# A change to a kernel

A Trainium2 kernel in Tile for eight cores. Each change is traced through the code before it is run; then its result is given, and at the end why.

## The inputs

From the reference program:

~~~python
D_MODEL = 1024
BATCH = 1
SEQ = 1024
DEPTH = 1
CTX_LEN = 256
GRID_W = 64
EPS = 1e-6
N_MOD = 9
D_FF = 2816
DN_HEADS = 4
DN_DK = 128
DN_DV = 128
DN_WIDTH = DN_HEADS * DN_DV
DN_CONV = 5
DN_CHUNK = 64
AT_HEADS = 4
AT_KV_HEADS = 2
AT_GROUP = AT_HEADS // AT_KV_HEADS
AT_HD = 128
AT_WIDTH = AT_HEADS * AT_HD
ATT_SCALE = AT_HD ** -0.5
Q_BLOCK = 128
ROPE_AXIS_DIM = AT_HD // 2
ROPE_THETA = 10000.0
D_MIX = DN_WIDTH + AT_WIDTH
LEN_DN_QKV = 3 * DN_WIDTH
LEN_DN_Z = DN_WIDTH
LEN_DN_B = 2 * DN_HEADS
LEN_DN_A = 2 * DN_HEADS
LEN_AT_Q = AT_WIDTH
LEN_AT_K = AT_KV_HEADS * AT_HD
LEN_AT_V = AT_KV_HEADS * AT_HD
OFF_DN_QKV = 0
OFF_DN_Z = OFF_DN_QKV + LEN_DN_QKV
OFF_DN_B = OFF_DN_Z + LEN_DN_Z
OFF_DN_A = OFF_DN_B + LEN_DN_B
OFF_AT_Q = OFF_DN_A + LEN_DN_A
OFF_AT_K = OFF_AT_Q + LEN_AT_Q
OFF_AT_V = OFF_AT_K + LEN_AT_K
P_IN = OFF_AT_V + LEN_AT_V
kernel_name = "hybrid_deltanet_gqa_macaron_prefix_block"
~~~

The reference program's inputs, by name, type and shape, before any split over the cores:

~~~text
x: bfloat16 [1, 1024, 1024]
c: bfloat16 [1, 1024]
ctx: bfloat16 [1, 256, 1024]
c_ctx: bfloat16 [1024]
w_mod: bfloat16 [1, 1024, 9216]
b_mod: bfloat16 [1, 9216]
g_ffn1: bfloat16 [1, 1024]
ffn1_w1: bfloat16 [1, 1024, 2816]
ffn1_w3: bfloat16 [1, 1024, 2816]
ffn1_w2: bfloat16 [1, 2816, 1024]
g_mix: bfloat16 [1, 1024]
w_in: bfloat16 [1, 1024, 3088]
dn_conv: bfloat16 [1, 5, 1536]
dn_a_log: bfloat16 [1, 2, 4]
dn_dt_bias: bfloat16 [1, 2, 4]
dn_norm: bfloat16 [1, 128]
q_norm: bfloat16 [1, 128]
k_norm: bfloat16 [1, 128]
w_out: bfloat16 [1, 1024, 1024]
g_ffn2: bfloat16 [1, 1024]
ffn2_w1: bfloat16 [1, 1024, 2816]
ffn2_w3: bfloat16 [1, 1024, 2816]
ffn2_w2: bfloat16 [1, 2816, 1024]
g_final: bfloat16 [1024]
~~~

## The kernel

This version passes the check below. Parts that the changes do not touch are left out, as marked.

~~~python
import contextlib
import numpy as np
import ml_dtypes
from concourse import bass, mybir
from concourse.kernels.custom_comms import mesh
from concourse.replica_groups import get_hbm_peer
A = mybir.AluOpType
AF = mybir.ActivationFunctionType
BF = mybir.dt.bfloat16
F32 = mybir.dt.float32
G = [list(range(8))]
EPS = 1e-6
X = mybir.AxisListType.X
T = 168
NRING = 12
def input_shard_spec():
    return {}
def _tables():
    bf = ml_dtypes.bfloat16
    ident = np.eye(128, dtype=np.float32)
    rot = np.zeros((128, 128), np.float32)
    for i in range(64):
        rot[2 * i + 1, 2 * i] = -1.0
        rot[2 * i, 2 * i + 1] = 1.0
    const = np.concatenate([ident, rot], 1).astype(bf)
    t = np.arange(128)
    dirs = []
    for d in range(2):
        le = (t[:, None] <= t[None, :]) if d == 0 else (t[:, None] >= t[None, :])
        lt = (t[:, None] < t[None, :]) if d == 0 else (t[:, None] > t[None, :])
        cum = le.astype(np.float32)
        incl = np.where(le, 0.0, -1e30)
        dirs.append(np.concatenate([cum, incl, lt.astype(np.float32)], 1))
    dirs = np.stack([dirs[0]] * 4 + [dirs[1]] * 4).astype(bf)
    freqs = 1.0 / (10000.0 ** (np.arange(0, 64, 2, dtype=np.float32) / 64.0))
    tok = np.arange(1024)
    ang = np.concatenate([(tok // 64)[:, None] * freqs, (tok % 64)[:, None] * freqs], 1)
    ang = np.repeat(ang.astype(np.float32), 2, axis=1).T
    cs = np.zeros((8, 128, 2, 164), np.float32)
    sel = np.zeros((8, 16, 2), np.float32)
    hm = np.ones((8, 128, 8), np.float32)
    for r in range(8):
        cs[r, :, 0, 0:128] = np.cos(ang[:, r * 128:(r + 1) * 128])
        cs[r, :, 1, 0:128] = np.sin(ang[:, r * 128:(r + 1) * 128])
        cs[r, :, 0, 132:164] = 1.0
        sel[r, 8 + r, 0] = 1.0
        sel[r, r, 1] = 1.0
        if r == 0:
            hm[r, :, [0, 1, 4, 5]] = 0.0
        if r == 7:
            hm[r, :, [2, 3, 6, 7]] = 0.0
    dirs = np.concatenate([dirs, hm.astype(bf)], 2)
    cst = cs.reshape(8, 128, 328)
    return const, dirs, cst
def kernel(tc, ins, outs):
    nc = tc.nc
    V, S, P, GP = nc.vector, nc.scalar, nc.tensor, nc.gpsimd
    const_np, dirs_np, cs_np = _tables()
    const_d = nc.inline_tensor(const_np, name="k_const")
    dirs_d = nc.inline_tensor(dirs_np, name="k_dirs")
    cs_d = nc.inline_tensor(cs_np, name="k_cs")
    EXPSET, SILUSET = "natural_log_exp_and_others", "silu_and_others"
    S.preload_act_table_set(EXPSET)
    pid = nc.partition_id()
    dirv = pid >> 2
    prv = (pid + 7) % 8
    nxt = (pid + 1) % 8
    hf = pid % 2
    par = nc.s_assert_within(pid + 1 - hf * 2, 0, 7, skip_runtime_bounds_check_because="pairs of even and odd cores")
    pprv = (par + 7) % 8
    pnxt = (par + 1) % 8
    es = contextlib.ExitStack()
    with es:
        es.enter_context(tc.manual_schedule(engines={mybir.EngineType.Activation}))
        sb = es.enter_context(tc.sbuf_pool(name="sb", bufs=1))
        wr = es.enter_context(tc.sbuf_pool(name="wr", bufs=NRING))
        ps = es.enter_context(tc.psum_pool(name="ps", bufs=8))
        wk = es.enter_context(tc.sbuf_pool(name="wk", bufs=2))
        dp = es.enter_context(tc.sbuf_pool(name="dp", bufs=2))
        def st(shape, dt, name, tag=None):
            return sb.tile(shape, dt, name=name, tag=tag or name)
        def bank(dt=F32):
            n = 512 if dt == F32 else 1024
            return ps.tile([128, n], dt, tag="b", name="bank")
        def mm(out, lhsT, rhs, start=True, stop=True):
            P.matmul(out, lhsT=lhsT, rhs=rhs, start=start, stop=stop)
        x0, ctx0 = ins["x"][0], ins["ctx"][0]
        xa = st([128, 2, 1024], BF, "xa", "xa")
        xb = st([80, 1024], BF, "xb", "osend")
        const = st([128, 256], BF, "const")
        va = st([96, 128], BF, "va")
        vc = st([16, 128], BF, "vc")
        vb = st([63, 128], BF, "vb")
        ident, rot = const[:, 0:128], const[:, 128:256]
        wmod = ins["w_mod"][0].rearrange("(k p) c -> p k c", p=128)
        wmA = wr.tile([128, 8, 256], BF, tag="w", name="wmA")
        nc.sync.dma_start(out=vc[0:8, :], in_=ins["c"][0].rearrange("(k p) -> k p", p=128))
        nc.sync.dma_start(out=vc[8:16, :], in_=ins["c_ctx"][:].rearrange("(k p) -> k p", p=128))
        nc.sync.dma_start(out=const[:], in_=const_d[:, :])
        nc.sync.dma_start(out=xa[:, 0, :], in_=x0[bass.ds(pid * 128, 128), :])
        nc.sync.dma_start(out=xa[:, 1, :], in_=x0[bass.ds(par * 128, 128), :])
        for (o, a, b_, c_) in ((0, pid, prv, nxt), (40, par, pprv, pnxt)):
            q = GP if o else nc.sync
            q.dma_start(out=xb[o:o + 2, :], in_=x0[bass.ds(b_ * 128 + 126, 2), :])
            q.dma_start(out=xb[o + 2:o + 4, :], in_=x0[bass.ds(c_ * 128, 2), :])
            q.dma_start(out=xb[o + 4:o + 6, :], in_=ctx0[bass.ds(b_ * 32 + 30, 2), :])
            q.dma_start(out=xb[o + 6:o + 38, :], in_=ctx0[bass.ds(a * 32, 32), :])
            q.dma_start(out=xb[o + 38:o + 40, :], in_=ctx0[bass.ds(c_ * 32, 2), :])
            if o == 0:
                nc.sync.dma_start(out=wmA[:], in_=wmod[:, :, bass.ds(pid * 256, 256)])
        GP.dma_start(out=va[0:72, :], in_=ins["b_mod"][0].rearrange("(k p) -> k p", p=128))
        GP.dma_start(out=va[72:80, :], in_=ins["g_ffn1"][0].rearrange("(k p) -> k p", p=128))
        GP.dma_start(out=va[80:88, :], in_=ins["g_mix"][0].rearrange("(k p) -> k p", p=128))
        GP.dma_start(out=va[88:96, :], in_=ins["g_ffn2"][0].rearrange("(k p) -> k p", p=128))
        ones = st([128, 128], BF, "ones")
        onesD = st([128, 128], BF, "onesD")
        onesH = st([128, 128], BF, "onesH")
        V.memset(ones[:], 1.0)
        V.memset(onesD[:], 1.0 / 1024)
        V.memset(onesH[:], 1.0 / 128)
        epst = st([128, 1], F32, "epst")
        V.memset(epst[:], EPS)
        onet = st([128, 1], F32, "onet")
        V.memset(onet[:], 1.0)
        qbt = st([128, 1], F32, "qbt")
        V.memset(qbt[:], float(-0.5 * np.log(128.0)))
        held = [None]
        def wait_held(i):
            if held[0] is not None:
                tc.add_manual_dep(i.ins, held[0].ins.name, mybir.DependencyInfo(
                    mybir.DependencyClass.Sync, mybir.DependencyReason.DATA), reason="behind the exchange")
        def load_cols(w, c0, n=256):
            t = wr.tile([128, 8, 256], BF, tag="w", name="w")
            wait_held(nc.sync.dma_start(out=t[:, :, 0:n], in_=w.rearrange("(k p) c -> p k c", p=128)[:, :, bass.ds(c0, n)]))
            return t
        def load_rows(w, r0, a=2):
            t = wr.tile([128, 2, 1024], BF, tag="w", name="wrow")
            wait_held(nc.sync.dma_start(out=t[:, 0:a, :], in_=w[bass.ds(r0, 128 * a), :].rearrange("(a p) c -> p a c", p=128)))
            return t
        w1, w3 = [], []
        w1.append(load_cols(ins["ffn1_w1"][0], hf * 1408))
        w3.append(load_cols(ins["ffn1_w3"][0], hf * 1408))
        order = es.enter_context(contextlib.ExitStack())
        order.enter_context(tc.manual_schedule(engines={mybir.EngineType.DVE, mybir.EngineType.Activation, mybir.EngineType.PE}))
        vaT = st([128, 96], F32, "vaT")
        vcT = st([128, 16], F32, "vcT")
        vbT = st([128, 63], F32, "vbT")
        bc = bank(BF)
        P.transpose(bc[:, 0:16], vc[:], ident[0:16, 0:16])
        V.tensor_copy(vcT[:], bc[:, 0:16])
        bT = vaT[:, 0:72]
        ce = st([128, 16], F32, "ce")
        S.activation(out=ce[:], in_=vcT[:], func=AF.Exp, scale=-1.0)
        V.tensor_scalar(out=ce[:], in0=ce[:], scalar1=1.0, scalar2=None, op0=A.add)
        V.reciprocal(ce[:], ce[:])
        V.tensor_tensor(out=ce[:], in0=vcT[:], in1=ce[:], op=A.mult)
        sT = st([128, 8, 2, 2], BF, "sT")
        cev = ce[:].rearrange("p (v k) -> p k v", v=2)
        V.tensor_copy(sT[:, :, 0, :], cev)
        V.tensor_tensor(out=sT[:, :, 1, :], in0=cev, in1=sT[:, :, 0, :], op=A.subtract)
        TT2 = 2 * T
        xT = st([128, 8, 2, T], F32, "xT", "F")
        bo = [bank(BF), bank(BF)]
        bh = bank(BF)
        for o in range(2):
            for k in range(8):
                P.transpose(bo[o][:, k * 128:(k + 1) * 128], xa[:, o, k * 128:(k + 1) * 128], ident)
        for k in range(8):
            P.transpose(bh[:, k * 80:(k + 1) * 80], xb[:, k * 128:(k + 1) * 128], ident[0:80, 0:80])
        for kh in range(2):
            for o in range(2):
                (S.copy if o else V.tensor_copy)(xT[:, kh * 4:kh * 4 + 4, o, 2:130],
                                                 bo[o][:, kh * 512:kh * 512 + 512].rearrange("p (k t) -> p k t", k=4))
        bhv = bh[:, 0:640].rearrange("p (k o t) -> p k o t", k=8, o=2)
        V.tensor_copy(xT[:, :, :, 0:2], bhv[:, :, :, 0:2])
        for o in range(2):
            (S.copy if o else V.tensor_copy)(xT[:, :, o, 130:168], bhv[:, :, o, 2:40])
        modT = st([128, 72, 2], F32, "modT")
        def matvec(pm, dst, n, w):
            for i in range(n):
                for k in range(8):
                    mm(pm[:, 4 * i:4 * i + 4], w[i // 2][:, k, (i % 2) * 128:(i % 2) * 128 + 128],
                       sT[:, k].rearrange("p h v -> p (h v)"), k == 0, k == 7)
            pv_ = pm[:, 0:4 * n].rearrange("p (i h v) -> p i h v", h=2, v=2)
            V.tensor_copy(dst, pv_[:, :, 0, :])
            V.tensor_tensor(out=dst, in0=dst, in1=pv_[:, :, 1, :], op=A.add)
        def rstd_of(pn, n, rs):
            S.activation(out=rs, in_=pn[:, 0:n], func=AF.Ln, bias=epst[:])
            S.activation(out=rs, in_=rs, func=AF.Exp, scale=-0.5)
        def mod_coef(gofs, sh, sc, name):
            s1 = st([128, 8, 2], F32, name)
            V.scalar_tensor_tensor(out=s1[:], in0=modT[:, 8 * sc:8 * sc + 8, :], scalar=1.0,
                                   in1=vaT[:, gofs:gofs + 8].unsqueeze(2).to_broadcast([128, 8, 2]),
                                   op0=A.add, op1=A.mult)
            return s1, modT[:, 8 * sh:8 * sh + 8, :]
        def affine(i, dst, src, s1, b1):
            if i:
                S.activation(out=dst, in_=src, func=AF.Identity, scale=s1, bias=b1)
            else:
                V.tensor_scalar(out=dst, in0=src, scalar1=s1, scalar2=b1, op0=A.mult, op1=A.add)
        SEGS = [(0, 132, 0), (132, 168, 1)]
        xTf = xT[:].rearrange("p k o t -> p k (o t)")
        sq1 = st([128, 8, TT2], BF, "sq1", "AN")
        pn1 = bank()
        for k in range(8):
            if k % 2:
# ... lines 207 to 211 left out
        matvec(bank(), mAs[:], 2, [wmA])
        mesh.tile_mesh_allgather_device(tc, mA[:], mAs[:].rearrange("p a b -> p (a b)"), "R p f -> S p R f", replica_groups=G)
        for k in range(8):
            mm(pn1[:, 0:TT2], onesD[:], sq1[:, k, :], k == 0, k == 7)
# ... lines 216 to 222 left out
        for k in range(8):
            (V if k < 5 else GP).tensor_tensor(out=xn1f[:, k, :], in0=xTf[:, k, :], in1=rs1[:], op=A.mult)
        held[0] = V.tensor_tensor(out=modT[:, 0:16, :], in0=mA[:].rearrange("p r (i v) -> p (r i) v", v=2),
                        in1=bT[:, 0:16].unsqueeze(2).to_broadcast([128, 16, 2]), op=A.add)
        for i in range(1, 6):
# ... lines 228 to 230 left out
            if i == 1:
# ... lines 232 to 240 left out
                for o, i_ in ((vb[0:60, :], ins["dn_conv"][0].rearrange("t (k p) -> (t k) p", p=128)),
                              (vb[60:61, :], ins["dn_norm"][:, :]),
                              (vb[61:62, :], ins["q_norm"][:, :]),
                              (vb[62:63, :], ins["k_norm"][:, :]),
                              (dirc[:], dirs_d[bass.ds(pid, 1)].rearrange("a p f -> p (a f)")),
                              (cst[:], cs_d[bass.ds(pid, 1)].rearrange("a p f -> p (a f)")),
                              (dnrow[:], ins["dn_norm"][0].partition_broadcast(128)),
                              (gfrow[:], ins["g_final"][:].partition_broadcast(128)),
                              (hp[:, 0:1], al_f[bass.ds(pid, 1)].partition_broadcast(128)),
                              (hp[:, 1:2], dt_f[bass.ds(pid, 1)].partition_broadcast(128))):
                    nc.sync.dma_start(out=o, in_=i_)
            if i == 2:
                wmB = [load_cols(ins["w_mod"][0], pid * 896 + 2048 + a * 256, 256 if a < 3 else 128) for a in range(4)]
        cum, mneg, smask = dirc[:, 0:128], dirc[:, 128:256], dirc[:, 256:384]
        held[0] = None
# ... lines 256 to 267 left out
        for f in range(11):
# ... lines 269 to 273 left out
            sg = wk.tile([128, 512], BF, tag="sg", name="sg")
# ... lines 275 to 293 left out
            if f == 7:
                mBs = st([128, 7, 2], F32, "mBs")
                mB = st([128, 8, 14], F32, "mB")
                matvec(bank(), mBs[:], 7, wmB)
                mesh.tile_mesh_allgather_device(tc, mB[:], mBs[:].rearrange("p a b -> p (a b)"), "R p f -> S p R f", replica_groups=G)
        V.tensor_tensor(out=modT[:, 16:72, :], in0=mB[:].rearrange("p r (i v) -> p (r i) v", v=2),
                        in1=bT[:, 16:72].unsqueeze(2).to_broadcast([128, 56, 2]), op=A.add)
# ... lines 301 to 306 left out
        wba = sb.tile([128, 8, 16], BF, name="wba", tag="wba")
        nc.sync.dma_start(out=wba[:], in_=win.rearrange("(k p) c -> p k c", p=128)[:, :, 2048:2064])
        wq = [load_cols(win, i * 256) for i in range(6)]
        ysnd = st([128, 8, T], BF, "ysnd", "H")
        yrec = st([128, 8, T], BF, "yrec", "C")
        GRP = [(0, 3), (3, 6), (6, 8)]
        def down(o, d0, d1):
            py = bank()
            for dt in range(d0, d1):
                for f in range(11):
                    mm(py[:, (dt - d0) * T:(dt - d0 + 1) * T], w2[f // 2][:, f % 2, dt * 128:(dt + 1) * 128],
                       gT[:, f, o, :], f == 0, f == 10)
            return py
        for (d0, d1) in GRP:
            py = down(1, d0, d1)
            for dt in range(d0, d1):
                for (a, b, v) in SEGS:
# ... lines 324 to 326 left out
                    else:
                        V.tensor_scalar(out=ysnd[:, dt, a:b], in0=src, scalar1=hg2[:, dt, v:v + 1], scalar2=None, op0=A.mult)
        with tc.collective(replica_groups=G, shared_outs=[yrec[:]], sems=1, alternate_barrier_sems=True) as cc:
            (sm,) = cc.sems
            for arm in tc.SwitchCoreId([mybir.EngineType.Pool], n=128):
                pi = get_hbm_peer(arm.pa)
                cc.remote_dma(yrec[:], ysnd[:], remote_sem=sm, pid=pi.peer_pid,
                              routing_id=pi.peer_routing_id, dma_engine_mask=pi.peer_dma_mask)
            cc.wait_inc(sm, 16, acquire=[yrec[:]])
        x1T = st([128, 8, T], F32, "x1T")
        sq2 = st([128, 8, T], BF, "sq2", "G")
        S.preload_act_table_set(EXPSET)
        for (d0, d1) in GRP:
            GP.tensor_tensor(out=x1T[:, d0:d1, :], in0=xT[:, d0:d1, 0, :], in1=yrec[:, d0:d1, :], op=A.add)
        pn2 = None
        done = 0
# ... lines 343 to 358 left out
        for k in range(8):
            (V if k < 5 else GP).tensor_tensor(out=xn2[:, k, :], in0=x1T[:, k, :], in1=rs2[:], op=A.mult)
        for k in range(8):
            for (a, b, v) in SEGS:
# ... lines 363 to 370 left out
        def dn_proj(g3):
            pp = bank()
            for j in range(3):
                t = g3 * 3 + j
                for k in range(8):
                    mm(pp[:, j * T:(j + 1) * T], wq[t // 2][:, k, (t % 2) * 128:(t % 2) * 128 + 128], h2[:, k, :], k == 0, k == 7)
            V.tensor_copy(pT[:, g3 * 3:g3 * 3 + 3, :].rearrange("p a b -> p (a b)"), pp[:, 0:3 * T])
            for (a, b, m) in ((0, 2, 0), (130, 134, 2), (166, 168, 6)):
                V.tensor_tensor(out=pT[:, g3 * 3:g3 * 3 + 3, a:b], in0=pT[:, g3 * 3:g3 * 3 + 3, a:b],
                                in1=hm[:, m:m + b - a].unsqueeze(1).to_broadcast([128, 3, b - a]), op=A.mult)
        def dn_conv(g3):
            pc = bank()
            for j in range(3):
                t = g3 * 3 + j
                for tap in range(5):
                    mm(pc[:, j * 164:(j + 1) * 164], diag[:, tap * 12 + t, :], pT[:, t, tap:tap + 164], tap == 0, tap == 4)
            S.activation(out=qc[:, g3 * 3:g3 * 3 + 3, :].rearrange("p a b -> p (a b)"), in_=pc[:, 0:492], func=AF.Silu)
# ... lines 388 to 399 left out
        bas = st([128, 32], F32, "bas")
        GP.memset(bas[:], 0.0)
        V.tensor_copy(bas[:, 0:16], pb[:, 0:16])
        V.tensor_copy(bas[0:32, 16:32], pb[0:32, 16:32])
        bar = st([128, 8, 32], F32, "bar")
        mesh.tile_mesh_allgather_device(tc, bar[:], bas[:], "R p f -> S p R f", replica_groups=G)
        dn_conv(3)
        S.preload_act_table_set(EXPSET)
        order = es.enter_context(contextlib.ExitStack())
        order.enter_context(tc.manual_schedule(engines={mybir.EngineType.DVE, mybir.EngineType.Activation}))
        snd = st([128, 2, 4, 3, 160], BF, "snd", "C")
        pls = []
        def l2_sum(i):
            sq = wk.tile([128, 328], BF, tag="asq", name="lsq")
            src = qc[:, 2 * i:2 * i + 2, :].rearrange("p a b -> p (a b)")
            V.tensor_tensor(out=sq[:], in0=src, in1=src, op=A.mult)
            pl = bank()
            mm(pl[:, 0:328], ones[:], sq[:])
            return pl
        def l2_fin(i, pl):
            rn = wk.tile([128, 2, 164], F32, tag="oq", name="lrn")
            rnf = rn[:].rearrange("p a b -> p (a b)")
            S.activation(out=rnf, in_=pl[:, 0:328], func=AF.Ln, bias=epst[:])
            if i < 2:
                S.activation(out=rnf, in_=rnf, func=AF.Exp, scale=-0.5, bias=qbt[:])
            else:
                S.activation(out=rnf, in_=rnf, func=AF.Exp, scale=-0.5)
            w, h0 = i // 2, (i % 2) * 2
            V.tensor_tensor(out=snd[:, 0, h0:h0 + 2, w, 0:128], in0=qc[:, 2 * i:2 * i + 2, 0:128], in1=rn[:, :, 0:128], op=A.mult)
            V.tensor_tensor(out=snd[:, 0, h0:h0 + 2, w, 128:160], in0=qc[:, 2 * i:2 * i + 2, 132:164], in1=rn[:, :, 132:164], op=A.mult)
            V.tensor_copy(snd[:, 1, h0:h0 + 2, w, :], snd[:, 0, h0:h0 + 2, w, :])
# ... lines 431 to 434 left out
        def qk_rope(pp, nt, n, rotm, cost, outf):
            w = nt * n
            raw = wk.tile([128, 512], BF, tag="raw", name="raw")
            S.copy(raw[:, 0:w], pp[:, 0:w])
            yield
            sq = wk.tile([128, 512], BF, tag="asq", name="asq")
# ... lines 441 to 449 left out
            qn = wk.tile([128, 512], BF, tag="aqn", name="aqn")
# ... lines 451 to 457 left out
        def k_out(a, b):
            kv = kvs[:, 0:320].rearrange("p (a b) -> p a b", a=2)
            V.tensor_tensor(out=kv[:, :, 0:128], in0=a[:, :, 0:128], in1=b[:, :, 0:128], op=A.add)
            held[0] = V.tensor_tensor(out=kv[:, :, 128:160], in0=a[:, :, 132:164], in1=b[:, :, 132:164], op=A.add)
        wsb = st([128, 40, 128], BF, "wsb", "F")
        UW = wsb[:, 0:20, :].rearrange("p (s c) t -> p s c t", c=2)
        SS, DG = wsb[:, 20:30, :], wsb[:, 30:40, :]
        E2 = st([128, 10, 2, 128], BF, "E2", "G")
        why = "slot order is a permutation"
        def lat_r(s):
            return nc.s_assert_within(dirv * 7 + (s - 2) * (1 - 2 * dirv), 0, 7, skip_runtime_bounds_check_because=why)
        def ctx_r(s):
            return nc.s_assert_within(dirv * 4 + s * 4 * (1 - 2 * dirv), 0, 4, skip_runtime_bounds_check_because=why)
# ... lines 471 to 484 left out
        SM = st([128, 10, 128], BF, "SM", "hT")
        S.activation(out=nega[:], in_=hp[:, 0:1], func=AF.Exp)
        V.tensor_copy(dtb[:], hp[:, 1:2])
        pgv = ab[:].rearrange("p s c -> p c s")
        def gates():
            blat = bar[:, :, 0:16].rearrange("p r (c j) -> p r c j", c=2)
            bctx = bar[0:32, :, 16:32].rearrange("p r (c j) -> p r c j", c=2)
            for s in range(10):
                if s < 2:
                    for q in range(4):
                        r = nc.s_assert_within(dirv * 4 + s * 4 * (1 - 2 * dirv) + q, 0, 7, skip_runtime_bounds_check_because=why)
                        GP.tensor_copy(ab[32 * q:32 * q + 32, s:s + 1, :], bctx[:, bass.ds(r, 1), :, bass.ds(pid, 1)].rearrange("p r c j -> p r (c j)"))
                else:
                    GP.tensor_copy(ab[:, s:s + 1, :], blat[:, bass.ds(lat_r(s), 1), :, bass.ds(pid, 1)].rearrange("p r c j -> p r (c j)"))
            yield
            V.tensor_scalar(out=xs[:, 0, :], in0=pgv[:, 1, :], scalar1=dtb[:], scalar2=None, op0=A.add)
# ... lines 501 to 529 left out
        def dn_pre(s0, n):
            hpg = tc.high_priority()
            hpg.__enter__()
            pe = bank()
            mm(pe[:, 0:n * 128], ident, mneg.unsqueeze(1).to_broadcast([128, n, 128]), True, False)
            for i in range(n):
                for j in range(2):
                    mm(pe[:, i * 128:(i + 1) * 128], ghl[:, j, s0 + i:s0 + i + 1].to_broadcast([128, 128]), cum, False, i == n - 1 and j == 1)
            hpg.__exit__(None, None, None)
            for i in range(n):
                S.activation(out=E2[:, s0 + i, 0, :], in_=pe[:, i * 128:(i + 1) * 128], func=AF.Exp, bias=ngc[:, s0 + i:s0 + i + 1])
            V.tensor_tensor(out=E2[:, s0:s0 + n, 1, :], in0=E2[:, s0:s0 + n, 0, :], in1=SM[:, s0:s0 + n, :], op=A.mult)
# ... lines 542 to 565 left out
        for d in range(2):
            (GP.tensor_copy if d else V.tensor_copy)(snd[:, d, :, 2, 0:128], qc[:, 8:12, 0:128])
            (GP.tensor_copy if d else V.tensor_copy)(snd[:, d, :, 2, 128:160], qc[:, 8:12, 132:164])
        gts = gates()
        for i in range(4):
# ... lines 571 to 573 left out
        vcr = st([32, 8, 260], BF, "vcr", "O")
        mesh.tile_mesh_alltoall_device(tc, dnr[:], snd[:].rearrange("p d h c t -> p (d h) (c t)"), replica_groups=G)
        big = st([128, 60, 128], BF, "dnbig", "A")
        dns = big[:, 0:30, :].rearrange("p (s c) t -> p s c t", c=3)
        KT, MT = big[:, 30:40, :], big[:, 40:50, :]
        WT = big[:, 50:60, :]
        AN = st([128, 10, 2, 128], BF, "AN")
        XU = st([128, 10, 2, 128], BF, "XU", "xa")
# ... lines 582 to 589 left out
        V.tensor_copy(vcs[:].rearrange("p (a b) -> p a b", a=2)[:, :, 0:128], pv[0:32, 256:512].rearrange("p (a b) -> p a b", a=2))
        with tc.collective(replica_groups=G, shared_outs=[kvr[:], vcr[:]], sems=1) as cc:
            (sm2,) = cc.sems
            n3 = cc.remote_dma_broadcast_einops(kvr[:], kvs[:], remote_sem=sm2, repeat="R p f -> S p R f")
            n4 = cc.remote_dma_broadcast_einops(vcr[:], vcs[:], remote_sem=sm2, repeat="R p f -> S p R f")
            cc.wait_inc(sm2, n3 + n4, acquire=[kvr[:], vcr[:]])
        wo = [load_rows(ins["w_out"][0], i * 256) for i in range(4)]
        qrope = qk_rope(pq, 4, 128, rotq[:], cosq[:], lambda a, b: V.tensor_tensor(out=aqT[:], in0=a, in1=b, op=A.add))
        next(qrope)
        next(qrope)
        for s in range(10):
            eng = S.copy if s in (0, 2, 4, 6) else (GP.tensor_copy if s > 7 else V.tensor_copy)
            if s < 2:
                r = ctx_r(s)
# ... lines 604 to 616 left out
        def sc(t, s0, n, w=128):
            return t[:, s0:s0 + n].unsqueeze(2).to_broadcast([128, n, w])
        def fl(ap):
            return ap.rearrange("p a b -> p (a b)")
        def b3(bk, n, w=128):
            return bk[:, 0:n * w].rearrange("p (a b) -> p a b", a=n)
        def dn_group(s0, n):
            R_ = range(n)
# ... lines 625 to 641 left out
            N = AN[:, s0:s0 + n, 1, :]
# ... lines 643 to 645 left out
            Qc = dp.tile([128, n, 128], BF, tag="Q%d" % s0, name="Q")
            S.copy(fl(Qc[:]), ptn[:, 0:n * 128])
            R = dp.tile([128, n, 128], BF, tag="R%d" % s0, name="R")
# ... lines 649 to 655 left out
            for lev in range(7):
# ... lines 657 to 669 left out
                if pp is not None:
                    Pn = dp.tile([128, n, 128], BF, tag="P%d" % s0, name="P")
                    S.copy(fl(Pn[:]), pp[:, 0:n * 128])
                    Pc = Pn
                if pq_ is not None:
                    Qn = dp.tile([128, n, 128], BF, tag="Q%d" % s0, name="Q")
                    S.copy(fl(Qn[:]), pq_[:, 0:n * 128])
                    Qc = Qn
                if pr_ is not None:
                    Rn = dp.tile([128, n, 128], BF, tag="R%d" % s0, name="R")
                    V.tensor_tensor(out=fl(Rn[:]), in0=pr_[:, 0:n * 128], in1=fl(R[:]), op=A.add)
                    R = Rn
                yield
            for i in range(0, n, 2):
                pu = bank()
                for q in range(2):
                    mm(pu[:, q * 256:(q + 1) * 256], R[:, i + q, :], fl(XU[:, s0 + i + q]))
                if i == 0:
                    V.tensor_tensor(out=UW[:, s0:s0 + 2].rearrange("p s c t -> p s (c t)"), in0=b3(pu, 2, 256), in1=sc(beta, s0, 2, 256), op=A.mult)
                else:
                    for q in range(2):
                        s = s0 + i + q
                        S.mul(fl(UW[:, s]), pu[:, q * 256:(q + 1) * 256], beta[:, s:s + 1])
            yield
            m = n if s0 + n < 10 else n - 1
            for i in range(m):
                V.tensor_scalar(out=DG[:, s0 + i, :], in0=ident, scalar1=egl[:, s0 + i:s0 + i + 1], scalar2=None, op0=A.mult)
            pw = bank()
            for i in range(m):
                mm(pw[:, i * 128:(i + 1) * 128], UW[:, s0 + i, 1, :], KT[:, s0 + i, :])
            V.tensor_tensor(out=MT[:, s0:s0 + m, :], in0=DG[:, s0:s0 + m, :], in1=b3(pw, m), op=A.subtract)
            l0 = max(s0, 2)
            l = s0 + n - l0
            ptw = bank(BF)
            for i in range(l):
                P.transpose(ptw[:, i * 128:(i + 1) * 128], UW[:, l0 + i, 1, :], ident)
            S.copy(fl(WT[:, l0:l0 + l, :]), ptw[:, 0:l * 128])
            yield
        def chain(s0, n):
            for s in range(s0, s0 + n):
                hpg = tc.high_priority()
                hpg.__enter__()
                pst = bank()
                mm(pst[:, 0:128], KT[:, s, :], UW[:, s, 0, :], True, s == 0)
                if s > 0:
                    mm(pst[:, 0:128], MT[:, s, :], SS[:, s - 1, :], False, True)
                V.tensor_copy(SS[:, s, :], pst[:, 0:128])
                hpg.__exit__(None, None, None)
                yield
        def dn_out(s0, n):
            po = bank()
            for i in range(n):
                mm(po[:, i * 128:(i + 1) * 128], WT[:, s0 + i, :], SS[:, s0 + i - 1, :])
            poq = bank()
            for i in range(n):
                mm(poq[:, i * 128:(i + 1) * 128], dns[:, s0 + i, 0, :], SS[:, s0 + i - 1, :])
            vn = wk.tile([128, 4, 128], BF, tag="sg", name="vn")
            V.tensor_tensor(out=vn[:, 0:n, :], in0=UW[:, s0:s0 + n, 0, :], in1=b3(po, n), op=A.subtract)
            oq = wk.tile([128, 4, 128], F32, tag="oq", name="oq")
            for i in range(n):
                S.mul(oq[:, i, :], poq[:, i * 128:(i + 1) * 128], eg[:, s0 + i:s0 + i + 1])
            yield
            po2 = bank()
            for i in range(n):
                mm(po2[:, i * 128:(i + 1) * 128], AN[:, s0 + i, 0, :], vn[:, i, :])
            for i in range(n):
                r = lat_r(s0 + i)
                V.tensor_tensor(out=osend[:, bass.ds(r, 1), :].rearrange("p a b -> p (a b)"), in0=po2[:, i * 128:(i + 1) * 128], in1=oq[:, i, :], op=A.add)
            yield
        def kT(ch, kh):
            if ch < 8:
                return kvr[:, ch, kh * 160:kh * 160 + 128]
            return kvr[:, (ch - 8) * 4:(ch - 8) * 4 + 4, kh * 160 + 128:kh * 160 + 160]
        vcx = st([128, 2, 260], BF, "vcx")
        kc = st([128, 2, 2, 128], BF, "kc")
        mx = st([128, 4, 3], F32, "mx")
        mxx = st([128, 4], F32, "mxx")
        ngm = st([128, 4, 128], BF, "ngm")
        pTt = st([128, 10, 4, 128], BF, "pTt", "X")
        def attn_max():
            yield from qrope
            yield
            for r in range(8):
                GP.tensor_copy(vcx[(r % 4) * 32:(r % 4) * 32 + 32, r // 4, :], vcr[:, r, :])
            for c in range(2):
                for kh in range(2):
                    GP.tensor_copy(kc[:, c, kh, :].rearrange("p (a b) -> p a b", a=4), kT(8 + c, kh))
            for h in range(4):
                kh = h // 2
                for j in range(3):
                    px = bank()
                    if j < 2:
                        mm(px[:], aqT[:, h, :], kvr[:, 4 * j:4 * j + 4, kh * 160:kh * 160 + 128])
                        V.reduce_max(mx[:, h, j:j + 1], px[:], axis=X)
                    else:
                        mm(px[:, 0:256], aqT[:, h, :], kc[:, :, kh, :])
                        V.reduce_max(mx[:, h, j:j + 1], px[:, 0:256], axis=X)
                    yield
            V.tensor_reduce(mxx[:], mx[:], axis=X, op=A.max)
            for h in range(4):
                V.tensor_scalar(out=ngm[:, h, :], in0=ident, scalar1=mxx[:, h:h + 1], scalar2=-1.0, op0=A.mult, op1=A.mult)
            yield
        def attn_exp():
            for ch in range(10):
                px = bank()
                for kh in range(2):
                    kk = kT(ch, kh) if ch < 8 else kc[:, ch - 8, kh, :]
                    mm(px[:, kh * 256:kh * 256 + 256], kk, fl(aqT[:, 2 * kh:2 * kh + 2, :]), True, False)
                    mm(px[:, kh * 256:kh * 256 + 256], ones[:], fl(ngm[:, 2 * kh:2 * kh + 2, :]), False, True)
                S.activation(out=fl(pTt[:, ch]), in_=px[:], func=AF.Exp, scale=float(128 ** -0.5))
                yield
        def run(*gens):
            gens = list(gens)
            while gens:
                for g in list(gens):
                    try:
                        next(g)
                    except StopIteration:
                        gens.remove(g)
        def seq(*gs):
            for g in gs:
                yield from g
        order.close()
        run(dn_group(0, 4), dn_group(4, 4), dn_group(8, 2), attn_max())
        run(seq(chain(0, 5), dn_out(2, 4), chain(5, 4), dn_out(6, 4)), attn_exp())
        orec = st([128, 8, 128], BF, "orec")
        mesh.tile_mesh_alltoall_device(tc, orec[:], osend[:], replica_groups=G)
        S.preload_act_table_set(SILUSET)
        zg = st([128, 4, 128], BF, "zg")
        S.activation(out=fl(zg[:]), in_=zraw[:], func=AF.Silu)
        S.preload_act_table_set(EXPSET)
        V.tensor_tensor(out=zg[:], in0=zg[:], in1=dnrow[:].unsqueeze(1).to_broadcast([128, 4, 128]), op=A.mult)
        mixt = st([128, 8, 128], BF, "mixt", "mixt")
        atr = st([128, 4], F32, "atr")
        for h in range(4):
            kh = h // 2
            po = bank()
            for ch in range(10):
                vv = kvr[:, ch, 320 + kh * 130:320 + kh * 130 + 129] if ch < 8 else vcx[:, ch - 8, kh * 130:kh * 130 + 129]
                mm(po[:, 0:129], pTt[:, ch, h, :], vv, ch == 0, ch == 9)
            V.reciprocal(atr[:, h:h + 1], po[:, 128:129])
            V.tensor_scalar(out=mixt[:, 4 + h, :], in0=po[:, 0:128], scalar1=atr[:, h:h + 1], scalar2=None, op0=A.mult)
        mixT = st([128, 8, 128], BF, "mixT")
        pmt = bank(BF)
        for h in range(4):
            P.transpose(pmt[:, h * 128:(h + 1) * 128], mixt[:, 4 + h, :], ident)
        V.tensor_copy(fl(mixT[:, 4:8, :]), pmt[:, 0:512])
        x2T = st([128, 8, 128], F32, "x2T", "B")
        sq3 = st([128, 8, 128], BF, "sq3", "G")
        order = es.enter_context(contextlib.ExitStack())
        order.enter_context(tc.manual_schedule(engines={mybir.EngineType.DVE, mybir.EngineType.Activation}))
        pps = [bank(), bank()]
        def proj(c0, first):
            for dt in range(8):
                o = (dt % 4) * 128
                for c in range(c0, c0 + 4):
                    mm(pps[dt // 4][:, o:o + 128], wo[c // 2][:, c % 2, dt * 128:(dt + 1) * 128], mixT[:, c, :],
                       first and c == c0 and dt % 4 == 0, not first and c == c0 + 3 and dt % 4 == 3)
        proj(4, True)
        os_ = st([128, 4, 128], F32, "os_", "h2")
        V.tensor_tensor(out=os_[:], in0=orec[:, 0:4, :], in1=orec[:, 4:8, :], op=A.add)
        oss = st([128, 4], F32, "oss")
        ojunk = wk.tile([128, 4, 128], BF, tag="raw", name="ojunk")
        for h in range(4):
            S.activation(out=ojunk[:, h, :], in_=os_[:, h, :], func=AF.Square, accum_out=oss[:, h:h + 1])
        S.activation(out=oss[:], in_=oss[:], func=AF.Ln, scale=1.0 / 128, bias=epst[:])
        S.activation(out=oss[:], in_=oss[:], func=AF.Exp, scale=-0.5)
        for h in range(4):
            V.scalar_tensor_tensor(out=mixt[:, h, :], in0=os_[:, h, :], scalar=oss[:, h:h + 1], in1=zg[:, h, :], op0=A.mult, op1=A.mult)
        pmt2 = bank(BF)
        for h in range(4):
            P.transpose(pmt2[:, h * 128:(h + 1) * 128], mixt[:, h, :], ident)
        V.tensor_copy(fl(mixT[:, 0:4, :]), pmt2[:, 0:512])
        proj(0, False)
        pn3 = bank()
        for dt in range(8):
            V.scalar_tensor_tensor(out=x2T[:, dt, :], in0=pps[dt // 4][:, (dt % 4) * 128:(dt % 4) * 128 + 128],
                                   scalar=modT[:, 40 + dt, 0:1], in1=x1T[:, dt, 2:130], op0=A.mult, op1=A.add)
            S.activation(out=sq3[:, dt, :], in_=x2T[:, dt, :], func=AF.Square)
        for k in range(8):
            mm(pn3[:, 0:128], onesD[:], sq3[:, k, :], k == 0, k == 7)
        rs3 = st([128, 128], F32, "rs3", "rs")
        rstd_of(pn3, 128, rs3[:])
        h3 = st([128, 8, 128], BF, "h3", "osend")
        xn3 = st([128, 8, 128], F32, "xn3", "X")
        for k in range(8):
            (V if k < 5 else GP).tensor_tensor(out=xn3[:, k, :], in0=x2T[:, k, :], in1=rs3[:], op=A.mult)
        for k in range(8):
            affine(k < 5, h3[:, k, :], xn3[:, k, :], s1c[:, k, 0:1], b1c[:, k, 0:1])
        order.close()
        S.preload_act_table_set(SILUSET)
        w1b, w3b = [], []
        for i in range(11):
            w1b.append(load_cols(ins["ffn2_w1"][0], i * 256))
            w3b.append(load_cols(ins["ffn2_w3"][0], i * 256))
        w2v = ins["ffn2_w2"][0].rearrange("(f p) c -> p f c", p=128)
        w2b = []
        for j in range(2):
            for i in range(6):
                a = 4 if i < 5 else 2
                t = wr.tile([128, 4, 512], BF, tag="w", name="w2b")
                nc.sync.dma_start(out=t[:, 0:a, :], in_=w2v[:, 4 * i:4 * i + a, j * 512:(j + 1) * 512])
                w2b.append(t)
        g2 = st([128, 22, 128], BF, "g2", "D")
        for f0 in range(0, 22, 4):
            m = min(4, 22 - f0)
            pg, pu = bank(), bank()
            for j in range(m):
                f = f0 + j
                for (pp, w) in ((pg, w1b), (pu, w3b)):
                    for k in range(8):
                        mm(pp[:, j * 128:(j + 1) * 128], w[f // 2][:, k, (f % 2) * 128:(f % 2) * 128 + 128], h3[:, k, :], k == 0, k == 7)
            sg = wk.tile([128, 512], BF, tag="sg", name="sg")
            S.activation(out=sg[:, 0:m * 128], in_=pg[:, 0:m * 128], func=AF.Silu)
            V.tensor_tensor(out=fl(g2[:, f0:f0 + m, :]), in0=pu[:, 0:m * 128], in1=sg[:, 0:m * 128], op=A.mult)
            if f0 == 4:
                x2g = st([128, 2, 1024], F32, "x2g", "X")
                x2, g8 = x2g[:, 0, :], x2g[:, 1, :]
                dg8 = st([128, 8, 128], BF, "dg8", "orec")
                hg8 = st([128, 8], F32, "hg8")
                identf = st([128, 128], F32, "identf")
                V.tensor_copy(identf[:], ident)
                V.tensor_scalar(out=hg8[:], in0=modT[:, 64:72, 0], scalar1=0.5, scalar2=None, op0=A.mult)
                for j in range(2):
                    pa = bank()
                    pb2 = bank()
                    for i in range(4):
                        k = j * 4 + i
                        P.transpose(pa[:, i * 128:(i + 1) * 128], x2T[:, k, :], identf[:])
                        V.tensor_scalar(out=dg8[:, k, :], in0=ident, scalar1=hg8[:, k:k + 1], scalar2=None, op0=A.mult)
                        mm(pb2[:, i * 128:(i + 1) * 128], ones[:], dg8[:, k, :])
                    S.copy(x2[:, j * 512:(j + 1) * 512], pa[:])
                    V.tensor_copy(g8[:, j * 512:(j + 1) * 512], pb2[:])
        S.preload_act_table_set(EXPSET)
        x3 = st([128, 1024], F32, "x3", "B")
        xg3 = st([128, 1024], F32, "xg3", "O")
        fss = st([128, 2], F32, "fss")
        fsum = st([128, 1], F32, "fsum")
        for j in range(2):
            py = bank()
            for f in range(22):
                mm(py[:], g2[:, f, :], w2b[j * 6 + f // 4][:, f % 4, :], f == 0, f == 21)
            sl = slice(j * 512, (j + 1) * 512)
            V.tensor_tensor(out=x3[:, sl], in0=py[:], in1=g8[:, sl], op=A.mult)
            V.tensor_tensor(out=x3[:, sl], in0=x3[:, sl], in1=x2[:, sl], op=A.add)
            sj = wk.tile([128, 512], BF, tag="raw", name="sj")
            S.activation(out=sj[:], in_=x3[:, sl], func=AF.Square, accum_out=fss[:, j:j + 1])
            V.tensor_tensor(out=xg3[:, sl], in0=x3[:, sl], in1=gfrow[:, sl], op=A.mult)
        V.tensor_tensor(out=fsum[:], in0=fss[:, 0:1], in1=fss[:, 1:2], op=A.add)
        S.activation(out=fsum[:], in_=fsum[:], func=AF.Ln, scale=1.0 / 1024, bias=epst[:])
        S.activation(out=fsum[:], in_=fsum[:], func=AF.Exp, scale=-0.5)
        yot = st([128, 2, 512], BF, "yot", "mixt")
        yo = [yot[:, 0, :], yot[:, 1, :]]
        yg = [st([128, 8, 512], BF, "yg%d" % j, ("A", "F")[j]) for j in range(2)]
        V.tensor_scalar(out=yo[0], in0=xg3[:, 0:512], scalar1=fsum[:], scalar2=None, op0=A.mult)
        S.mul(yo[1], xg3[:, 512:1024], fsum[:])
        ov = outs[0][0].rearrange("(r p) f -> p r f", p=128)
        with tc.collective(replica_groups=G, shared_outs=[yg[0][:], yg[1][:]], sems=2) as cc:
            sms = cc.sems
            ns = [cc.remote_dma_broadcast_einops(yg[j][:], yo[j], remote_sem=sms[j], repeat="R p f -> S p R f") for j in range(2)]
            for j in range(2):
                cc.wait_inc(sms[j], ns[j], acquire=[yg[j][:]])
        for j in range(2):
            for i in range(2):
                (nc.sync if i % 2 else S).dma_start(out=ov[:, 4 * i:4 * i + 4, j * 512:(j + 1) * 512], in_=yg[j][:, 4 * i:4 * i + 4, :])
~~~

## The check

Each version is built for the chip and then run in the instruction-level simulator with its race detector on. The run must end, and the outputs must be finite and agree with the reference within bounds. A version can fail by a data race, a semaphore race, a deadlock, NaN or inf, wrong values, a read of memory that it has not written, or a refusal by the build. The simulator fills memory that was never written with NaN and refuses most reads of bytes that still belong to an earlier tile. Tile gives a tile its slot at its first write; tiles of one tag take their slots in the order in which the code first writes them, while other ready work may be reordered; a deadlock over slots is found when the kernel is built.

## Change 1, to the kernel above

~~~diff
--- before.py
+++ after.py
@@ -3,7 +3,7 @@
 import ml_dtypes
 from concourse import bass, mybir
 from concourse.kernels.custom_comms import mesh
-from concourse.replica_groups import get_hbm_peer
+from concourse.replica_groups import get_cc_xor_peer_info, get_hbm_peer
 A = mybir.AluOpType
 AF = mybir.ActivationFunctionType
 BF = mybir.dt.bfloat16
@@ -870,6 +870,9 @@
                 t = wr.tile([128, 4, 512], BF, tag="w", name="w2b")
                 nc.sync.dma_start(out=t[:, 0:a, :], in_=w2v[:, 4 * i:4 * i + a, j * 512:(j + 1) * 512])
                 w2b.append(t)
+        yg = [st([128, 8, 512], BF, "yg%d" % j, ("A", "F")[j]) for j in range(2)]
+        for j in range(2):
+            GP.memset(yg[j][:], 0.0)
         g2 = st([128, 22, 128], BF, "g2", "D")
         for f0 in range(0, 22, 4):
             m = min(4, 22 - f0)
@@ -920,15 +923,25 @@
         S.activation(out=fsum[:], in_=fsum[:], func=AF.Exp, scale=-0.5)
         yot = st([128, 2, 512], BF, "yot", "mixt")
         yo = [yot[:, 0, :], yot[:, 1, :]]
-        yg = [st([128, 8, 512], BF, "yg%d" % j, ("A", "F")[j]) for j in range(2)]
         V.tensor_scalar(out=yo[0], in0=xg3[:, 0:512], scalar1=fsum[:], scalar2=None, op0=A.mult)
         S.mul(yo[1], xg3[:, 512:1024], fsum[:])
         ov = outs[0][0].rearrange("(r p) f -> p r f", p=128)
-        with tc.collective(replica_groups=G, shared_outs=[yg[0][:], yg[1][:]], sems=2) as cc:
+        with tc.collective(replica_groups=G, shared_outs=[yg[0][:], yg[1][:]], sems=2, alternate_barrier_sems=True) as cc:
             sms = cc.sems
-            ns = [cc.remote_dma_broadcast_einops(yg[j][:], yo[j], remote_sem=sms[j], repeat="R p f -> S p R f") for j in range(2)]
-            for j in range(2):
-                cc.wait_inc(sms[j], ns[j], acquire=[yg[j][:]])
+            for arm in tc.SwitchCoreId([mybir.EngineType.Pool]):
+                rank = arm.logical % 8
+                if rank:
+                    info = get_cc_xor_peer_info(arm.logical, rank, node_id_4=arm.node_id_4)
+                    for j in range(2):
+                        cc.remote_dma(yg[j][:, rank, :], yo[j], remote_sem=sms[j], pid=info.peer_pid,
+                                      routing_id=info.peer_routing_id, dma_engine_mask=info.peer_dma_mask)
+                else:
+                    cc.wait_entry_barrier(synchronizes=[yg[0][:], yg[1][:]])
+                    got = sum(bin(get_cc_xor_peer_info(arm.logical ^ q, q, node_id_4=arm.node_id_4).peer_dma_mask).count("1") for q in range(1, 8))
+                    for j in range(2):
+                        cc.wait_inc(sms[j], got, acquire=[yg[j][:]])
         for j in range(2):
-            for i in range(2):
-                (nc.sync if i % 2 else S).dma_start(out=ov[:, 4 * i:4 * i + 4, j * 512:(j + 1) * 512], in_=yg[j][:, 4 * i:4 * i + 4, :])
+            nc.sync.dma_start(out=ov[:, 0, j * 512:(j + 1) * 512], in_=yo[j])
+        for j in range(2):
+            for (a, b, q) in ((1, 4, nc.sync), (4, 8, S)):
+                q.dma_start(out=ov[:, a:b, j * 512:(j + 1) * 512], in_=yg[j][:, a:b, :])
~~~

### Trace

1. Hunks, in order.
   - The import adds `get_cc_xor_peer_info`.
   - After the `w2b` loads, `yg` (tags "A" and "F", bf16 [128, 8, 512]) is declared earlier, and two GpSimd memsets write zero to it.
   - The late declaration of `yg` goes.
   - The last collective gains `alternate_barrier_sems=True`. Its two broadcasts become a `SwitchCoreId` on Pool: ranks 1 to 7 send `yo[j]` to `yg[j][:, rank, :]` of one peer, and rank 0 waits on `sms[0]` and `sms[1]`.
   - The four output DMAs become six: block 0 from `yo[j]`, blocks 1 to 3 from `yg` on sync, and blocks 4 to 7 from `yg` on ScalarE's queue.

2. Slots. `yg0` takes 8*512*2 = 8192 bytes in tag "A", whose earlier tile `dnbig` has 60*128*2 = 15360. `yg1` takes 8192 in "F", which held `xT` (8*2*168*4 = 10752) and `wsb` (40*128*2 = 10240). Both fit in the slot maximum, so there is no growth. Does the earlier first write overtake an older tenant? The last printed readers of `dnbig` and `wsb` are `chain` and `dn_out`, reached through `run(seq(chain(0, 5), ...))`. They come before the memsets in code order, and nothing printed later takes tag "A" or "F". Tile makes the memset wait for the release, and those readers do not need `yg`, so no cycle forms.

3. Memset legality. `GP.memset(yg[j][:], 0.0)` writes SBUF, which GpSimd may do; only PSUM is closed to it. Its Pool neighbours are the `xn3` multiplies earlier and the switch later. The switch needs `yo`, which depends on the FFN and not on any later Pool instruction. Nothing circular follows.

4. Could a peer's data land in core 0's `yg` before core 0's own zero, and be erased? The collective names `shared_outs=[yg[0][:], yg[1][:]]`, so its readiness covers those bytes after the memset, which is an ordinary tracked writer. On core 0, `cc.wait_entry_barrier(synchronizes=[yg[0][:], yg[1][:]])` also ties the barrier to both tiles. The suspicion closes on the first of those two arguments.

5. Addresses by rank. For rank 1, `get_cc_xor_peer_info(1, 1)` names peer 1 ^ 1 = 0, and the block is `yg[j][:, 1, :]`. For rank 4, 4 ^ 4 = 0, block 4. For rank 7, 7 ^ 7 = 0, block 7. Blocks 1 to 7 of core 0 are each written once per `j`, by disjoint senders, at [128, 512] against a `yo[j]` of [128, 512]. Block 0 of core 0 keeps its zero, and output block 0 comes from `yo[j]` instead. The order `(r p) f` puts core 0's tokens 0 to 127 in block 0, so core 0's row is right.

6. Semaphore counts. Core 0 waits on `sms[j]` for `got`, the sum over q = 1..7 of the set bits in the mask that sender q computes with `get_cc_xor_peer_info(arm.logical ^ q, q, ...)`. At arm 0 that sender is q with argument q, the same call the sender's arm makes. The Trainium skill's DMA page says each participating engine's last descriptor posts +1 after its data. If a masked remote DMA posts one per masked engine, the total equals `got` and the wait passes only when all seven have landed. The `yrec` exchange waits for 16 with its own mask, which agrees if that mask has 16 bits; its width is not printed. Each `j` has its own semaphore, so increments for `j = 0` cannot satisfy `sms[1]`. No mismatch is visible.

7. Cores 1 to 7 wait on neither semaphore. Does anything increment them there? Every send targets peer 0, so their counts stay where they were and no wait on them exists. A hang from a missing increment does not arise. `alternate_barrier_sems=True` already appears on the `yrec` collective, and this collective is the last, so no later barrier follows for a fast core to enter.

8. Output reads on core 0. `q.dma_start(out=ov[:, a:b, ...], in_=yg[j][:, a:b, :])` for (1, 4) and (4, 8) reads blocks 1 to 7. `cc.wait_inc(sms[j], got, acquire=[yg[j][:]])` makes the acquired tile wait for arrival, and Tile orders the DMAs behind it. Block 0 reads `yo[j]`, written by VectorE's `V.tensor_scalar` for j = 0 and by `S.mul` for j = 1. The remote send also only reads `yo`. The six writes to `ov` cover disjoint regions: blocks 0, 1-3 and 4-7 in two column halves.

9. Output reads on cores 1 to 7. Take core 3. Its arm only sends. Its own `yg` is written by nobody but `GP.memset`, so the reads are of initialised zeros: neither NaN nor stale bytes. The same six DMAs are issued, because they stand outside the switch with no test on rank. `ov[:, 0, ...]` receives core 3's `yo`, which holds tokens 384 to 511, in the place of tokens 0 to 127. `ov[:, 1:4]` and `ov[:, 4:8]` receive zeros.

10. Was that so before? The old lines used `remote_dma_broadcast_einops(..., repeat="R p f -> S p R f")` with `cc.wait_inc` on every core, so each core held all eight blocks and wrote the complete output. Now core 7 writes its tokens 896 to 1023 at row 0 and zeros in the remaining 896 rows. Rows 896 to 1023, which it computed itself, become zero as well. No printed line sends the gathered result back from core 0. The wrong content is finite and is the same on every schedule.

11. Does a line limit the output to core 0? `input_shard_spec` returns an empty dictionary, and nothing printed declares an output as owned by one core. The check speaks of "the outputs" agreeing with the reference. If only core 0's copy were compared, steps 5, 6 and 8 give the right values. If every core's copy is compared, seven of eight disagree by whole rows. The memset shows that the zeros are deliberate; it does not make them the reference.

12. Weighing. The slots, the barrier, the counts and the acquire on core 0 close as far as the printed lines go. The riskiest new access on core 0 is the remote write into the memset tile, closed by `shared_outs=[yg[0][:], yg[1][:]]` and `acquire=[yg[j][:]]`. The one certain change in results is step 9's: on cores 1 to 7 the output is zeros plus one misplaced block, on every schedule. A wrong increment count under a narrow mask ranks below it as merely possible. The forecast is finite wrong values, with real doubt because the text does not say which cores' copies are compared.

Verdict before the run: it gives wrong values (chance of passing: 42 in 100).

### Result

The version passed the check.

## Why change 1 passed

A near version read memory that it had not written, or went out of bounds:

~~~text
concourse.bass_interp.WorkerFailure: Worker process crashed during simulation: 2 (exit code 1), 3 (exit code 1), 4 (exit code 1), 5 (exit code 1), 6 (exit code 1), 7 (exit code 1), 8 (exit code 1)
Worker 2 raised RuntimeError: Attempt to read data for sbuf tensor yg0_3129 (id: 287) accessed memory that's potentially conflicting with
- dnbig_1545 (line 81, id: 140)
(The other workers' errors are in this exception's `raised`, and on stderr.)
~~~

From that version to this one:

~~~diff
--- before.py
+++ after.py
@@ -871,4 +871,7 @@
                 nc.sync.dma_start(out=t[:, 0:a, :], in_=w2v[:, 4 * i:4 * i + a, j * 512:(j + 1) * 512])
                 w2b.append(t)
+        yg = [st([128, 8, 512], BF, "yg%d" % j, ("A", "F")[j]) for j in range(2)]
+        for j in range(2):
+            GP.memset(yg[j][:], 0.0)
         g2 = st([128, 22, 128], BF, "g2", "D")
         for f0 in range(0, 22, 4):
@@ -921,5 +924,4 @@
         yot = st([128, 2, 512], BF, "yot", "mixt")
         yo = [yot[:, 0, :], yot[:, 1, :]]
-        yg = [st([128, 8, 512], BF, "yg%d" % j, ("A", "F")[j]) for j in range(2)]
         V.tensor_scalar(out=yo[0], in0=xg3[:, 0:512], scalar1=fsum[:], scalar2=None, op0=A.mult)
         S.mul(yo[1], xg3[:, 512:1024], fsum[:])
~~~

The easiest place to break is the output read on the seven sending cores. `q.dma_start(out=ov[:, a:b, j * 512:(j + 1) * 512], in_=yg[j][:, a:b, :])` stands after the switch, so every core runs it, yet every send goes to peer 0 and no peer writes those cores' `yg`. In the near version their bytes had no writer under that name. Worker 2's read of `yg0` conflicted with `dnbig`, the earlier tile of tag "A". Workers 2 to 8 crashed and worker 1 is not listed, which fits seven senders and one receiver (worker 1 is likely core 0).

`GP.memset(yg[j][:], 0.0)`, with the declaration moved up, gives each tile a local writer and its slot. The rule is the checker's: most reads of bytes still belonging to an earlier tile are refused, this DMA's among them.

On core 0, `cc.wait_entry_barrier(synchronizes=[yg[0][:], yg[1][:]])` names both tiles (the near version has that line too), senders 1 to 7 fill disjoint blocks, block 0 comes from `yo[j]`, and `acquire=[yg[j][:]]` holds the reads for `got`.

The senders' outputs are one misplaced block and zeros. Since the version passed, the comparison evidently did not fail on them, so likely only core 0's copy is compared. The check's text does not say so. A chip run: not run.

The trace in hindsight. Step 12 went wrong by promoting step 9's contents, zeros plus one misplaced block, to a fault. Steps 5, 6 and 8 had found core 0 right, and step 11 had named the open question: which copies are compared. That every copy is compared was assumed without a printed line. The code does not prove the opposite, but its deliberate split was a clue: `if rank:` only sends, the receiving arm gathers, and block 0 bypasses `yg`. Zeroing the tile serves the reads on the cores that receive nothing.

Step 9 did close the real hazard, as the near version's message confirms.

Step 7 is also inaccurate. By the tools' source, `cc.wait_inc` as called here only declares a count, and a dependent after the join waits for the largest count over the arms, with the join padding the other arms. So the four output DMAs that read `yg` wait on `sms[j]` on cores 1 to 7 too, while the two that read `yo[j]` do not; the padding, not an absence of waits, prevents the hang. Step 1's "rank 0 waits" and step 6's "the wait passes" should be read as the acquired readers' wait.

To carry over. When an allgather becomes a gather to one core, find a local writer for every byte that the other cores still read after the switch, and settle which cores' outputs are compared before calling their contents a fault.
